# A change to a kernel

A Trainium2 kernel in raw Bass. Each change is traced through the code before it is run; then its result is given, and at the end why.

## The inputs

From the reference program:

~~~python
D_MODEL = 1024
BATCH = 1
SEQ = 1024
DEPTH = 2
DEC_BATCH = 1
DEC_SEQ = 1024
PAST_LEN = 128
N_MIXERS = 2
HEAD_DIM = 64
N_HEADS_A = 16
DILATIONS = ((128, 1), (512, 4), (2048, 16))
N_DIL = len(DILATIONS)
DIL_BLOCK_Q = 64
N_BUCKETS = 32
T5_MAX_DISTANCE = 1024
N_HEADS_B = 16
GRID_W = 64
NA_KH = 8
NA_KW = 16
NA_COL_BLOCK = 16
NA_KEY_COLS = NA_COL_BLOCK + NA_KW
N_GROUPS = 4
EXPERTS_PER_GROUP = 8
N_EXPERTS = N_GROUPS * EXPERTS_PER_GROUP
TOP_K = 2
D_EXPERT = 512
ALPHA = (2 * DEPTH) ** 0.25
BETA = (8 * DEPTH) ** -0.25
N_A_LAYERS = (DEPTH + 1) // 2
N_B_LAYERS = DEPTH // 2
LN_EPS = 1e-5
NEG_INF = -1e30
kernel_name = "hybrid_dilated_neighbourhood_hmoe_encoder"
_drawn_inputs = setup_inputs
def setup_inputs(seed: int = 0) -> dict:
    key = jax.random.key(seed)
    ks = jax.random.split(key, 17)
    f32 = jnp.float32
    def nrm(k, shape, scale):
        return jax.random.normal(k, shape, f32) * scale
    da = N_HEADS_A * HEAD_DIM
    db = N_HEADS_B * HEAD_DIM
    return {
        "x_prompt": nrm(ks[0], (BATCH, SEQ, D_MODEL), 1.0),
        "x_sample": nrm(ks[1], (DEC_BATCH, DEC_SEQ, D_MODEL), 1.0),
        "t5_table": nrm(ks[2], (N_BUCKETS, N_HEADS_A), 0.5),
        "w_qkv_a": nrm(ks[3], (N_A_LAYERS, D_MODEL, N_DIL * 3 * da), D_MODEL ** -0.5),
        "w_o_a": nrm(ks[4], (N_A_LAYERS, da, D_MODEL), BETA * da ** -0.5),
        "w_qkv_b": nrm(ks[5], (N_B_LAYERS, D_MODEL, 3 * db), D_MODEL ** -0.5),
        "w_o_b": nrm(ks[6], (N_B_LAYERS, db, D_MODEL), BETA * db ** -0.5),
        "rpb_b": nrm(ks[7], (N_B_LAYERS, N_HEADS_B, 2 * NA_KH - 1, 2 * NA_KW - 1), 0.5),
        "ln_g": 1.0 + nrm(ks[8], (DEPTH, 2, D_MODEL), 0.02),
        "ln_b": nrm(ks[9], (DEPTH, 2, D_MODEL), 0.02),
        "w_rg": nrm(ks[10], (DEPTH, D_MODEL, N_GROUPS), D_MODEL ** -0.5),
        "b_rg": nrm(ks[11], (DEPTH, N_GROUPS), 0.01),
        "w_re": nrm(ks[12], (DEPTH, D_MODEL, N_EXPERTS), D_MODEL ** -0.5),
        "b_re": nrm(ks[13], (DEPTH, N_EXPERTS), 0.01),
        "w1": nrm(ks[14], (DEPTH, N_EXPERTS, D_MODEL, D_EXPERT), D_MODEL ** -0.5),
        "w3": nrm(ks[15], (DEPTH, N_EXPERTS, D_MODEL, D_EXPERT), D_MODEL ** -0.5),
        "w2": nrm(ks[16], (DEPTH, N_EXPERTS, D_EXPERT, D_MODEL), BETA * D_EXPERT ** -0.5),
    }
def setup_inputs(seed=0):
    import zlib
    import numpy as np
    out = dict(_drawn_inputs(seed))
    spreads = {}
    factors = {'t5_table': 2.685, 'b_rg': 7.175, 'b_re': 6.652}
    for name, (base, spread) in spreads.items():
        noise = np.random.default_rng([zlib.crc32(name.encode()), seed]).standard_normal(out[name].shape)
        drawn = base * np.exp(spread * noise) if base else spread * noise
        out[name] = __import__('jax').numpy.asarray(drawn.astype(out[name].dtype))
    for name, factor in factors.items():
        out[name] = (out[name] * factor).astype(out[name].dtype)
    return out
~~~

## The kernel

This version passes the check below. Parts that the changes do not touch are left out, as marked.

~~~python
from contextlib import ExitStack, contextmanager
import math
import numpy as np
import concourse.bass as bass
from concourse import mybir
F32 = mybir.dt.float32
F32R = mybir.dt.float32r
BF16 = mybir.dt.bfloat16
I32 = mybir.dt.int32
U32 = mybir.dt.uint32
ALU = mybir.AluOpType
ACT = mybir.ActivationFunctionType
AX = mybir.AxisListType
P = 128
D = 1024
KC = D // P
# ... lines 17 to 19 left out
TILES = TOKENS // P
SEQ_TILES = SEQ // P
HALF = 512
HEADS = 16
HD = 64
PAIRS = HEADS // 2
# ... lines 26 to 35 left out
N_GROUPS = 4
# ... lines 37 to 41 left out
ALPHA = (2 * DEPTH) ** 0.25
# ... lines 43 to 84 left out
    cols = (kc[None] >= start[:, None]) & (kc[None] < start[:, None] + NA_KW)
    edge = np.where(cols, 0.0, NEG).astype(np.float32)
    t = np.arange(IN_TN) + IN_T0
    rows = (t[None] >= row[:, None] - NA_KH // 2) & (t[None] < row[:, None] + NA_KH // 2)
# ... lines 89 to 93 left out
        lo = min(max(2 * i - NA_KH // 2, 0), GRID_H - NA_KH)
        hi = min(max(2 * i + 1 - NA_KH // 2, 0), GRID_H - NA_KH) + NA_KH
# ... lines 96 to 122 left out
        self.x1 = dram("x1", (TOKENS, D))
# ... lines 124 to 129 left out
    def sem(name):
        taken.append(nc.alloc_semaphore(f"{tag}_{name}"))
        return taken[-1]
# ... lines 133 to 135 left out
def project_qkv(nc, tag, x, w, ident, classes, qT, kT, v, clear=(), bias=None):
    with ExitStack() as ctx:
        def sb(name, shape, dt=F32):
            return ctx.enter_context(nc.sbuf_tensor(f"{tag}_{name}", shape, dt))
        sem = ctx.enter_context(phase_semaphores(nc, tag))
        n_g = len(classes)
# ... lines 142 to 144 left out
        W_PARTS = 4
        WK = KC // W_PARTS
# ... lines 147 to 151 left out
        w_raw = sb("w_raw", [P, 2, KC, HALF])
# ... lines 153 to 155 left out
        ps_x = ctx.enter_context(nc.psum_tensor(f"{tag}_ps_x", [P, 2, 4, P], F32))
        ps_out = ctx.enter_context(nc.psum_tensor(f"{tag}_ps_out", [P, BANKS, HALF], F32))
        x_loaded = [sem(f"x_loaded{i}") for i in range(X_BUFS)]
        w_loaded = [sem(f"w_loaded{i}") for i in range(2)]
# ... lines 160 to 257 left out
                def load_x(i):
                    if i >= X_BUFS:
                        sp.wait_ge(x_turned, 2 * (i - X_BUFS) + 2)
                    sp.dma_start(x_rows[:, i % X_BUFS, :], x[bass.ts(i, P), :]).then_inc(x_loaded[i % X_BUFS], 16)
# ... lines 262 to 285 left out
                def turn(i):
                    pe.wait_ge(x_loaded[i % X_BUFS], 16 * (i // X_BUFS + 1))
                    for h in range(2):
                        if i >= 1:
                            pe.wait_ge(x_lo_done, 2 * (i - 1) + h + 1)
                        for k in range(4):
                            done = pe.transpose(ps_x[:, h, k, :], x_rows[:, i % X_BUFS, bass.ts(4 * h + k, P)],
                                                ident[:])
                        done.then_inc(x_turned, 1)
# ... lines 295 to 417 left out
        self.rows = ctx.enter_context(nc.sbuf_tensor("bias_rows_sb", [HEADS, N_ROW], F32))
        self.scratch, self.rpb, self.c_edge, self.c_inner = scratch, rpb, c_edge, c_inner
def bias_rows(nc, t5_table, c_bucket, rows):
    with ExitStack() as ctx:
        sem = ctx.enter_context(phase_semaphores(nc, "br"))
        table = ctx.enter_context(nc.sbuf_tensor("br_table", [N_BUCKETS + 1, HEADS], F32))
        select = ctx.enter_context(nc.sbuf_tensor("br_select", [N_BUCKETS + 1, N_ROW], F32))
        ps = ctx.enter_context(nc.psum_tensor("br_ps", [P, N_DIL, REL_ROW], F32))
# ... lines 426 to 445 left out
def dilated_attention(nc, ident, scratch):
# ... lines 447 to 462 left out
    with ExitStack() as ctx:
        def sb(name, shape, dt=F32):
            return ctx.enter_context(nc.sbuf_tensor(f"da_{name}", shape, dt))
        sem = ctx.enter_context(phase_semaphores(nc, "da"))
# ... lines 467 to 473 left out
        rows = sb("rows", [P, 2, JOBS, OROW])
        ps_s = ctx.enter_context(nc.psum_tensor("da_ps_s", [P, 4, 2, KEYS], F32))
        ps_t = ctx.enter_context(nc.psum_tensor("da_ps_t", [P, 2, 4, P], F32))
        ps_o = ctx.enter_context(nc.psum_tensor("da_ps_o", [P, 2, HALF], F32))
        padded = sem("padded")
# ... lines 479 to 482 left out
        exped = sem("exped")
# ... lines 484 to 486 left out
        stepped = sem("stepped")
# ... lines 488 to 492 left out
        with nc.Block() as block:
# ... lines 494 to 549 left out
            def _(pe):
                def scores(j):
# ... lines 552 to 557 left out
                    for head in range(2):
                        done = pe.matmul(ps_s[:, j % 4, head, 0:job["nk"]],
# ... lines 560 to 562 left out
                def transposes(j):
# ... lines 564 to 568 left out
                    for head in range(2):
                        for c in range(nc_):
                            done = pe.transpose(ps_t[:, j % 2, head * nc_ + c, :],
                                                prob[:, j % 2, head, bass.ts(c, P)], ident[:])
                    done.then_inc(turned, 1)
                def outputs(j):
# ... lines 575 to 579 left out
                    for head in range(2):
                        for c in range(nc_):
                            done = pe.matmul(ps_o[:, j % 2, bass.ts(head, V_COLS)], probT[:, j % 2, head * nc_ + c, :],
# ... lines 583 to 595 left out
            def _(dve):
                dve.memset(q_one[0:HD, :, :, 1, :], 0.0).then_inc(q_zeroed, 1)
                dve.memset(q_one[HD:P, :, :, 0, :], 0.0).then_inc(q_zeroed, 1)
                def add_bias(j):
# ... lines 600 to 606 left out
                    if j >= 3:
                        dve.wait_ge(exped, 2 * (j - 3) + 2)
                    dve.sem_inc(stepped, 1)
                    nk, col = job["nk"], job["bias"]
                    for head in range(2):
                        dve.tensor_tensor_reduce(
                            minus_s[:, j % 3, head, 0:nk], ps_s[:, j % 4, head, 0:nk],
                            bias[:, s, head, col:col + nk], -1.0, BIG, ALU.add, ALU.min,
                            rows[:, s, n, LOW + head:LOW + head + 1]).then_inc(biased, 1)
                def place(j):
# ... lines 617 to 619 left out
                    dve.tensor_copy(rows[:, u % 2, n, 0:LOW].rearrange("p (h x) -> p h x", h=2), own
# ... lines 621 to 628 left out
            def _(act):
                def store(u, g):
                    act.wait_ge(placed, u * JOBS + (g + 1) * SEQ_TILES)
                    for dst, src in out_rows(u, g):
                        act.dma_start(dst, src).then_inc(stored[u % 2], 16)
                def exps(j):
                    u, n, job = work[j]
                    for head in range(2):
# ... lines 637 to 639 left out
                        act.activation(prob[:, j % 2, head, 0:job["nk"]], minus_s[:, j % 3, head, 0:job["nk"]],
                                       ACT.Exp, bias=rows[:, u % 2, n, LOW + head:LOW + head + 1], scale=-1.0
                                       ).then_inc(exped, 1)
                def copy(j):
                    u, n, job = work[j]
                    act.wait_ge(turned, j + 1)
                    if j >= 2:
                        act.wait_ge(summed, j - 1)
                    m = 2 * job["nk"] // P
                    act.activation(probT[:, j % 2, 0:m, :], ps_t[:, j % 2, 0:m, :], ACT.Copy
                                   ).then_inc(turned_sb, 1)
                for j in range(ALL):
                    exps(j)
                    if j >= 1:
                        copy(j - 1)
                    if j >= SEQ_TILES + 5 and (j - 5) % SEQ_TILES == 0:
                        store(*divmod((j - 5) // SEQ_TILES - 1, N_DIL))
                copy(ALL - 1)
# ... lines 658 to 695 stand in the diff
        br = sb("br", [P, N_LOGITS])
        gain_sb = sb("gain", [P, D])
        shift_sb = sb("shift", [P, D])
# ... lines 699 to 711 stand in the diff
        stats = sb("stats", [P, 2, 6])
# ... lines 713 to 967 stand in the diff
            return ctx.enter_context(nc.sbuf_tensor(f"{tag}_{name}", shape, dt))
        self.logits = sb("logits", [P, TILES, N_GROUPS + N_EXPERTS])
        self.gates = sb("gates", [P, TILES, TOP_K])
        self.slots = sb("slots", [P, TILES, TOP_K], U32)
        self.table = sb("table", [1, 6, BLOCKS + 1], I32)
        (self.PACK, self.TOTAL, self.SIDE, self.FETCH, self.AHEAD, self.AFTER) = range(6)
def route_tokens(nc, tag, routing, c_iota, c_before, scratch):
    with ExitStack() as ctx:
        def sb(name, shape, dt=F32):
            return ctx.enter_context(nc.sbuf_tensor(f"{tag}_{name}", shape, dt))
        sem = ctx.enter_context(phase_semaphores(nc, tag))
        T, G, E, B = TILES, N_GROUPS, N_EXPERTS, BLOCKS + 1
        RING = 4
        iota = sb("iota", [P, B])
        before = sb("before", [P, P])
        ones = sb("ones", [P, P])
        rows = sb("rows", [P, RING, D])
        one = {n: sb(n, [P, T]) for n in ("g_max", "g_sum", "g_prob", "g_at", "max1", "at1", "max2", "at2", "gap",
                                          "gap_exp", "both", "share", "slot1", "slot2")}
        g_shift, g_exp, g_rank, g_one = (sb(n, [P, T, G]) for n in ("g_shift", "g_exp", "g_rank", "g_one"))
        masked, rank, one1, one2, both, base, picked = (sb(n, [P, T, E]) for n in (
            "masked", "rank", "one1", "one2", "chosen", "base", "picked"))
        totals, resets, running = (sb(n, [P, E, T]) for n in ("totals", "resets", "running"))
        steps = sb("steps", [P, MAX_BLOCKS_OF_ONE])
# ... lines 992 to 994 left out
        expert, change, used, new, count, side, fetch, ahead, after, none, pack = (sb(n, [1, B]) for n in (
            "expert", "change", "used", "new", "count", "side", "fetch", "ahead", "after", "none", "pack"))
        ps_before = ctx.enter_context(nc.psum_tensor(f"{tag}_ps_before", [P, T, E], F32))
        ps_total = ctx.enter_context(nc.psum_tensor(f"{tag}_ps_total", [P, T, E], F32))
        const_loaded = sem("const_loaded")
        chain = sem("chain")
        shifted = sem("shifted")
        exped = sem("exped")
# ... lines 1003 to 1007 left out
        logits, gates = routing.logits, routing.gates
# ... lines 1009 to 1014 left out
        with nc.Block() as block:
            @block.sync
            def _(sp):
                sp.dma_start(iota[:], c_iota).then_inc(const_loaded, 16)
                sp.dma_start(before[:], c_before).then_inc(const_loaded, 16)
# ... lines 1020 to 1025 left out
            def _(pool):
                pool.wait_ge(placed, 1)
                for t in range(TILES):
                    pool.wait_ge(rows_loaded[t % RING], 16 * (t // RING + 1))
                    for k in range(TOP_K):
                        pool.indirect_dma_start(
                            out=scratch.xs, out_offset=bass.IndirectOffsetOnAxis(
                                ap=routing.slots[:, t, k:k + 1], axis=0),
                            in_=rows[:, t % RING, :], in_offset=None).then_inc(scattered[t % RING], 16)
                for i in range(RING):
                    pool.wait_ge(scattered[i], 16 * TOP_K * (TILES // RING))
            @block.tensor
            def _(pe):
                pe.wait_ge(const_loaded, 32)
# ... lines 1040 to 1082 left out
                dve.tensor_tensor(o["gap"], o["max2"], o["max1"], ALU.subtract).then_inc(shifted, 1)
# ... lines 1084 to 1134 left out
def experts(nc, tag, routing, w1, w3, w2, ident, scratch):
    with ExitStack() as ctx:
        def sb(name, shape, dt=F32):
            return ctx.enter_context(nc.sbuf_tensor(f"{tag}_{name}", shape, dt))
        def ps(name, shape):
            return ctx.enter_context(nc.psum_tensor(f"{tag}_{name}", shape, F32))
        sem = ctx.enter_context(phase_semaphores(nc, tag))
        FC = D_EXPERT // P
# ... lines 1143 to 1156 left out
        ps_x = ps("ps_x", [P, 2, 4, P])
        ps_gate = ps("ps_gate", [P, D_EXPERT])
        ps_up = ps("ps_up", [P, D_EXPERT])
        ps_h = ps("ps_h", [P, FC, P])
# ... lines 1161 to 1163 left out
        x_loaded = sem("x_loaded")
# ... lines 1165 to 1191 left out
        def over_blocks(eng, body, start=1):
# ... lines 1193 to 1201 left out
                def load_x(b):
                    sp.wait_ge(x_turned, 2 * b + 2)
                    sp.dma_start(x_row[:], scratch.xs[bass.ds(b * P, P), :]).then_inc(x_loaded, 16)
# ... lines 1205 to 1248 left out
                def turn_x(b):
                    pe.wait_ge(x_loaded, 16 * b + 16)
                    for h in range(2):
                        if not first(b):
                            pe.wait_ge(x_lo, 2 * b + h - 1)
                        for k in range(4):
                            done = pe.transpose(ps_x[:, h, k, :], x_row[:, bass.ts(4 * h + k, P)], ident[:])
                        done.then_inc(x_turned, 1)
# ... lines 1257 to 1436 left out
        def sb(name, shape, dt=F32):
            return ctx.enter_context(nc.sbuf_tensor(f"{tag}_{name}", shape, dt))
        sem = ctx.enter_context(phase_semaphores(nc, tag))
        gain_sb = sb("gain", [P, D])
        shift_sb = sb("shift", [P, D])
        x1 = sb("x1", [P, RING, D])
# ... lines 1443 to 1445 left out
        stats = sb("stats", [P, 2, 6])
        mean_var = sb("mean_var", [P, 2, 2])
        power = sb("power", [P, 1])
        guess = sb("guess", [P, 2, 1])
        check, fix, rstd = (sb(n, [P, 1]) for n in ("check", "fix", "rstd"))
        centred = sb("centred", [P, D])
        x2 = sb("x2", [P, 2, D])
        ps_r = ctx.enter_context(nc.psum_tensor(f"{tag}_ps_r", [P, SETS, 2, HALF], F32))
        const_loaded = sem("const_loaded")
        x1_loaded = [sem(f"x1_loaded{i}") for i in range(RING)]
        gathered = [sem(f"gathered{i}") for i in range(RING)]
        ready = sem("ready")
        alphas_done = sem("alphas_done")
        weighted = sem("weighted")
        summed = sem("summed")
        halves = sem("halves")
        aggregated = sem("aggregated")
        var_done = sem("var_done")
        guessed = sem("guessed")
        checked = sem("checked")
        fixed = sem("fixed")
        rooted = sem("rooted")
        gained = sem("gained")
        done_rows = sem("done_rows")
        stepped = sem("stepped")
# ... lines 1471 to 1538 left out
                def measure(t):
                    u = t % 2
                    for h in range(2):
                        dve.wait_ge(summed, 2 * t + h + 1)
                        dve.bn_stats(stats[:, h, :], ps_r[:, t % SETS, h, :]).then_inc(halves, 1)
                    dve.wait_ge(halves, 2 * t + 2)
                    dve.sem_inc(stepped, 1)
                    dve.bn_aggr(mean_var[:, u, :], stats[:]).then_inc(aggregated, 1)
                    dve.wait_ge(aggregated, t + 1)
                    dve.tensor_scalar(mean_var[:, u, 1:2], mean_var[:, u, 1:2], LN_EPS, None, ALU.add
                                      ).then_inc(var_done, 1)
# ... lines 1550 to 1582 left out
        for head in range(2):
# ... lines 1584 to 1586 left out
        def sb(name, shape, dt=F32):
            return ctx.enter_context(nc.sbuf_tensor(f"ga_{name}", shape, dt))
        sem = ctx.enter_context(phase_semaphores(nc, "ga"))
# ... lines 1590 to 1596 left out
        rows = sb("rows", [P, 2, SEQ_TILES, OROW])
        ps_s = ctx.enter_context(nc.psum_tensor("ga_ps_s", [P, 2, 2, HALF], F32))
        ps_t = ctx.enter_context(nc.psum_tensor("ga_ps_t", [P, 2, 4, P], F32))
        ps_o = ctx.enter_context(nc.psum_tensor("ga_ps_o", [P, 2, HALF], F32))
# ... lines 1601 to 1604 left out
        stepped = sem("stepped")
        exped = sem("exped")
# ... lines 1607 to 1716 left out
                def store(u):
                    hp, s = units[u]
                    act.wait_ge(placed, (u + 1) * JOBS)
                    act.dma_start(scratch.o[0, bass.ts(s, SEQ), bass.ts(hp, OROW)].rearrange(
                        "(t p) n -> p t n", p=P), rows[:, s]).then_inc(stored[s], 16)
# ... lines 1722 to 1754 left out
    scratch = Scratch(nc)
    with nc.sbuf_tensor("ident", [P, P], F32) as ident:
# ... lines 1757 to 1792 left out
~~~

## The check

Each version is built for the chip and then run in the instruction-level simulator with its race detector on. The run must end, and the outputs must be finite and agree with the reference within bounds. A version can fail by a data race, a semaphore race, a deadlock, NaN or inf, wrong values, a read of memory that it has not written, or a refusal by the build. The simulator fills memory that was never written with NaN and refuses most reads of bytes that still belong to an earlier tile.

## Change 1, to the kernel above

~~~diff
--- before.py
+++ after.py
@@ -658,38 +658,23 @@
                 store(len(units) - 1, N_DIL - 1)
                 for i in range(2):
                     act.wait_ge(stored[i], 16 * N_STORE * PAIRS)
-def staged(eng, count, steps):
-    most = max(lag for lag, _ in steps)
-    first = most + (count - most) % 2
-    def turn(n):
-        for lag, fn in steps:
-            if 0 <= n - lag < count:
-                fn(n - lag, (n - lag) % 2)
-    for n in range(first):
-        turn(n)
-    with eng.Fori(0, (count - first) // 2) as i:
-        for w in range(2):
-            for lag, fn in steps:
-                fn(2 * i + (first + w - lag), (first + w - lag) % 2)
-    for n in range(count, count + most):
-        turn(n)
-def rounds(t, u):
-    return t // 2 + 1 if isinstance(t, int) else (t - u) // 2 + 1
 def first(t):
     return isinstance(t, int) and t == 0
 def row_broadcast(row):
     return bass.AP(row.tensor, row.offset, [[0, P], [1, row.shape[-1]]])
 def merge_and_norm(nc, tag, n_g, x, w_o, gain, shift, w_rg, b_rg, w_re, b_re, ident, logits, scratch):
     N_LOGITS = N_GROUPS + N_EXPERTS
-    MIX = 5 if n_g > 1 else 1
-    NORM = 8
+    W_PARTS = 4
+    WK = KC // W_PARTS
+    H_BANKS = 3
+    AHEAD = 3
     with ExitStack() as ctx:
         def sb(name, shape, dt=F32):
             return ctx.enter_context(nc.sbuf_tensor(f"{tag}_{name}", shape, dt))
         def ps(name, shape):
             return ctx.enter_context(nc.psum_tensor(f"{tag}_{name}", shape, F32))
         sem = ctx.enter_context(phase_semaphores(nc, tag))
-        w_raw = sb("w_raw", [P, 2, D])
+        w_raw = sb("w_raw", [P, KC, D])
         wo_hi = sb("wo_hi", [P, KC, D], F32R)
         wo_lo = sb("wo_lo", [P, KC, D], F32R)
         wr = sb("wr", [P, KC, P])
@@ -699,13 +684,10 @@
         o_in = sb("o_in", [P, 2, n_g, PAIRS * OROW])
         x_in = sb("x_in", [P, 2, D])
         low = sb("low", [P, HEADS])
-        gap = sb("gap", [P, n_g, HEADS])
-        part = sb("part", [P, n_g, HEADS])
-        mass = sb("mass", [P, n_g, HEADS])
+        gap, part, mass, weight = (sb(n, [P, n_g, HEADS]) for n in ("gap", "part", "mass", "weight"))
         total = sb("total", [P, HEADS])
         inverse = sb("inverse", [P, HEADS])
-        weight = sb("weight", [P, n_g, HEADS])
-        merged = sb("merged", [P, D])
+        merged = sb("merged", [P, 2, D])
         oT_hi = sb("oT_hi", [P, 2, KC, P], F32R)
         oT_lo = sb("oT_lo", [P, 2, KC, P], F32R)
         res = sb("res", [P, D])
@@ -713,255 +695,320 @@
         mean_var = sb("mean_var", [P, 2, 2])
         power = sb("power", [P, 1])
         guess = sb("guess", [P, 2, 1])
-        check = sb("check", [P, 1])
-        fix = sb("fix", [P, 1])
-        rstd = sb("rstd", [P, 1])
+        check, fix, rstd = (sb(n, [P, 1]) for n in ("check", "fix", "rstd"))
+        centred = sb("centred", [P, D])
         x1 = sb("x1", [P, 2, D])
         x1T = sb("x1T", [P, KC, P])
         ps_o = ps("ps_o", [P, 2, 4, P])
         ps_x = ps("ps_x", [P, 2, 4, P])
-        ps_h = ps("ps_h", [P, 2, HALF])
+        ps_h = ps("ps_h", [P, H_BANKS, HALF])
         ps_l = ps("ps_l", [P, P])
-        w_loaded = [sem(f"w_loaded{i}") for i in range(2)]
-        const_loaded = sem("const_loaded")
+        w_loaded = [sem(f"w_loaded{i}") for i in range(W_PARTS)]
+        norm_loaded, route_loaded = sem("norm_loaded"), sem("route_loaded")
         o_loaded = [sem(f"o_loaded{i}") for i in range(2)]
         x_loaded = [sem(f"x_loaded{i}") for i in range(2)]
-        padded = sem("padded")
-        wo_hi_done = sem("wo_hi_done")
-        wo_lo_done = sem("wo_lo_done")
-        mix = sem("mix")
-        small = sem("small")
-        stepped = sem("stepped")
-        outer = sem("outer")
-        exped = sem("exped")
-        middle = sem("middle")
-        merges = sem("merges")
-        o_turned = sem("o_turned")
-        o_hi = sem("o_hi")
-        o_lo = sem("o_lo")
-        projected = sem("projected")
-        added = sem("added")
-        normed = sem("normed")
-        guessed = sem("guessed")
-        x1_done = sem("x1_done")
-        scaled = sem("scaled")
-        x1_turned = sem("x1_turned")
-        x1T_done = sem("x1T_done")
-        routed = sem("routed")
-        logits_done = sem("logits_done")
         x1_stored = [sem(f"x1_stored{i}") for i in range(2)]
+        (padded, ready, wo_hi_done, wo_lo_done, lowest, gapped, exped, massed, totalled, inverted, weighted, scaled,
+         middle, outer, merges, o_turned, o_hi, o_lo, projected, added, halves, stepped, aggregated, var_done, guessed,
+         checked, gained, fixed, rooted, x1_done, x1_turned, x1T_done, routed, logits_done) = (sem(n) for n in (
+             "padded", "ready", "wo_hi_done", "wo_lo_done", "lowest", "gapped", "exped", "massed", "totalled",
+             "inverted", "weighted", "scaled", "middle", "outer", "merges", "o_turned", "o_hi", "o_lo", "projected",
+             "added", "halves", "stepped", "aggregated", "var_done", "guessed", "checked", "gained", "fixed", "rooted",
+             "x1_done", "x1_turned", "x1T_done", "routed", "logits_done"))
         def heads(slot, g):
             return o_in[:, slot, g].rearrange("p (a h d) -> p a h d", a=PAIRS, h=2)[:, :, :, 0:HD]
         def stat(slot, which):
             at = (LOW, HD)[which]
             return o_in[:, slot].rearrange("p g (a n) -> p g a n", n=OROW)[:, :, :, at:at + 2]
+        def by_pair(w):
+            return w.rearrange("p (a h) -> p a h", h=2)
+        def by_branch(w):
+            return w.rearrange("p g (a h) -> p g a h", h=2)
         def spread(w):
-            return w.rearrange("p (a h) -> p a h", h=2).unsqueeze(3).to_broadcast([P, PAIRS, 2, HD])
+            return by_pair(w).unsqueeze(3).to_broadcast([P, PAIRS, 2, HD])
         with nc.Block() as block:
             @block.sync
             def _(sp):
-                sp.dma_start(gain_sb[:], row_broadcast(gain)).then_inc(const_loaded, 16)
-                sp.dma_start(shift_sb[:], row_broadcast(shift)).then_inc(const_loaded, 16)
-                sp.dma_start(br[:, 0:N_GROUPS], row_broadcast(b_rg)).then_inc(const_loaded, 16)
-                sp.dma_start(br[:, N_GROUPS:], row_broadcast(b_re)).then_inc(const_loaded, 16)
-                sp.wait_ge(padded, 1)
-                sp.dma_start(wr[:, :, 0:N_GROUPS], w_rg.rearrange("(k p) n -> p k n", p=P)).then_inc(const_loaded, 16)
-                sp.dma_start(wr[:, :, N_GROUPS:N_LOGITS], w_re.rearrange("(k p) n -> p k n", p=P)
-                             ).then_inc(const_loaded, 16)
-                for k in range(KC):
-                    if k >= 2:
-                        sp.wait_ge(wo_lo_done, k - 1)
-                    sp.dma_start(w_raw[:, k % 2, :], w_o[bass.ts(k, P), :]).then_inc(w_loaded[k % 2], 16)
-                def load(t, u):
-                    sp.wait_ge(merges, t + 1)
-                    sp.dma_start(o_in[:, u], scratch.o[0:n_g, bass.ts(t, P), :].rearrange("g p n -> p g n")
-                                 ).then_inc(o_loaded[u], 16)
-                    sp.wait_ge(added, 2 * t + 2)
-                    sp.dma_start(x_in[:, u], x[bass.ts(t, P), :]).then_inc(x_loaded[u], 16)
-                staged(sp, TILES, [(0, load)])
+                def load_o(t):
+                    if t >= 2:
+                        sp.wait_ge(merges, t - 1)
+                    sp.dma_start(o_in[:, t % 2], scratch.o[0:n_g, bass.ts(t, P), :].rearrange("g p n -> p g n")
+                                 ).then_inc(o_loaded[t % 2], 16)
+                def load_x(t):
+                    if t >= 2:
+                        sp.wait_ge(added, 2 * (t - 2) + 2)
+                    sp.dma_start(x_in[:, t % 2], x[bass.ts(t, P), :]).then_inc(x_loaded[t % 2], 16)
+                load_o(0)
+                for i in range(W_PARTS):
+                    sp.dma_start(w_raw[:, WK * i:WK * i + WK, :],
+                                 w_o[WK * i * P:WK * (i + 1) * P, :].rearrange("(k p) n -> p k n", p=P)
+                                 ).then_inc(w_loaded[i], 16)
+                load_o(1)
+                load_x(0)
+                load_x(1)
+                for t in range(2, TILES + 2):
+                    if t < TILES:
+                        load_o(t)
+                    if t >= 4:
+                        load_x(t - 2)
             @block.tensor
             def _(pe):
-                pe.sem_inc(projected, 4)
-                pe.sem_inc(x1_turned, 4)
-                pe.sem_inc(routed, 1)
-                pe.wait_ge(const_loaded, 96)
-                def turn_x(t, u):
+                def turn_o(t):
+                    pe.wait_ge(merges, t + 1)
+                    for h in range(2):
+                        if t:
+                            pe.wait_ge(o_lo, 2 * (t - 1) + h + 1)
+                        for k in range(4):
+                            done = pe.transpose(ps_o[:, h, k, :], merged[:, t % 2, bass.ts(4 * h + k, P)], ident[:])
+                        done.then_inc(o_turned, 1)
+                def project(t, h):
+                    pe.wait_ge(o_lo, 2 * t + 2)
+                    bank, cols = (2 * t + h) % H_BANKS, bass.ts(h, HALF)
+                    if 2 * t + h >= H_BANKS:
+                        pe.wait_ge(added, 2 * t + h - H_BANKS + 1)
+                    for k in range(KC):
+                        if t == 0:
+                            pe.wait_ge(wo_lo_done, k // WK + 1)
+                        parts = ((oT_hi[:, t % 2, k], wo_hi[:, k, cols]), (oT_hi[:, t % 2, k], wo_lo[:, k, cols]),
+                                 (oT_lo[:, t % 2, k], wo_hi[:, k, cols]))
+                        for m, (stationary, moving) in enumerate(parts):
+                            done = pe.matmul(ps_h[:, bank, :], stationary, moving, start=(k == 0 and m == 0),
+                                             stop=(k == KC - 1 and m == 2))
+                    done.then_inc(projected, 1)
+                def turn_x(t):
                     pe.wait_ge(x1_done, t + 1)
                     for h in range(2):
-                        pe.wait_ge(x1T_done, 2 * t + h + 1)
+                        if t:
+                            pe.wait_ge(x1T_done, 2 * (t - 1) + h + 1)
                         for k in range(4):
-                            done = pe.transpose(ps_x[:, h, k, :], x1[:, u, bass.ts(4 * h + k, P)], ident[:])
+                            done = pe.transpose(ps_x[:, h, k, :], x1[:, t % 2, bass.ts(4 * h + k, P)], ident[:])
                         done.then_inc(x1_turned, 1)
-                def turn_o(t, u):
-                    pe.wait_ge(merges, t + 3)
-                    for h in range(2):
-                        pe.wait_ge(o_lo, 2 * t + h + 1)
-                        for k in range(4):
-                            done = pe.transpose(ps_o[:, h, k, :], merged[:, bass.ts(4 * h + k, P)], ident[:])
-                        done.then_inc(o_turned, 1)
-                def project(t, u):
-                    pe.wait_ge(o_lo, 2 * t + 4)
-                    pe.wait_ge(wo_lo_done, KC)
-                    for h in range(2):
-                        pe.wait_ge(added, 2 * t + h + 3)
-                        for k in range(KC):
-                            cols = bass.ts(h, HALF)
-                            parts = ((oT_hi[:, u, k], wo_hi[:, k, cols]), (oT_hi[:, u, k], wo_lo[:, k, cols]),
-                                     (oT_lo[:, u, k], wo_hi[:, k, cols]))
-                            for m, (stationary, moving) in enumerate(parts):
-                                done = pe.matmul(ps_h[:, h, :], stationary, moving, start=(k == 0 and m == 0),
-                                                 stop=(k == KC - 1 and m == 2))
-                        done.then_inc(projected, 1)
-                def route(t, u):
-                    pe.wait_ge(x1T_done, 2 * t + 4)
-                    pe.wait_ge(logits_done, t + 1)
+                def route(t):
+                    pe.wait_ge(x1T_done, 2 * t + 2)
+                    if t == 0:
+                        pe.wait_ge(route_loaded, 64)
+                    else:
+                        pe.wait_ge(logits_done, t)
                     for k in range(KC):
                         done = pe.matmul(ps_l[:], x1T[:, k, :], wr[:, k, :], start=(k == 0), stop=(k == KC - 1))
                     done.then_inc(routed, 1)
-                staged(pe, TILES, [(2, turn_x), (0, turn_o), (0, project), (2, route)])
+                turn_o(0)
+                for t in range(TILES):
+                    project(t, 0)
+                    if t + 1 < TILES:
+                        turn_o(t + 1)
+                    if t >= 2:
+                        turn_x(t - 2)
+                    project(t, 1)
+                    if t >= 2:
+                        route(t - 2)
+                for t in range(TILES - 2, TILES):
+                    turn_x(t)
+                    route(t)
             @block.scalar
             def _(act):
-                act.sem_inc(x1T_done, 2)
-                for i in range(2):
-                    act.sem_inc(x1_stored[i], 16)
-                for k in range(KC):
-                    act.wait_ge(w_loaded[k % 2], 16 * (k // 2 + 1))
-                    act.activation(wo_hi[:, k, :], w_raw[:, k % 2, :], ACT.Copy).then_inc(wo_hi_done, 1)
-                def exp(t, u):
+                def exp(t):
                     if n_g > 1:
-                        act.wait_ge(mix, MIX * t + 2)
+                        act.wait_ge(gapped, t + 1)
                         act.activation(part[:], gap[:], ACT.Exp).then_inc(exped, 1)
-                def store(t, u):
-                    act.wait_ge(x1_done, t + 1)
-                    act.dma_start(scratch.x1[bass.ts(t, P), :], x1[:, u, :]).then_inc(x1_stored[u], 16)
-                def copy_x(t, u):
-                    for h in range(2):
-                        act.wait_ge(x1_turned, 2 * t + h + 5)
-                        act.wait_ge(routed, t + 1)
-                        act.activation(x1T[:, 4 * h:4 * h + 4, :], ps_x[:, h], ACT.Copy).then_inc(x1T_done, 1)
-                def hi(t, u):
+                def scale(t):
+                    if n_g > 1:
+                        act.wait_ge(weighted, t + 1)
+                        for g in (0, 2):
+                            for head in range(HEADS):
+                                rows = heads(t % 2, g)[:, head // 2, head % 2, :]
+                                done = act.activation(rows, rows, ACT.Copy, scale=weight[:, g, head:head + 1])
+                        done.then_inc(scaled, 1)
+                def hi(t):
                     for h in range(2):
                         act.wait_ge(o_turned, 2 * t + h + 1)
-                        act.wait_ge(projected, 2 * t + 2)
-                        act.activation(oT_hi[:, u, 4 * h:4 * h + 4, :], ps_o[:, h], ACT.Copy).then_inc(o_hi, 1)
-                staged(act, TILES, [(0, exp), (2, store), (2, copy_x), (0, hi)])
+                        if t >= 2:
+                            act.wait_ge(projected, 2 * (t - 2) + 2)
+                        act.activation(oT_hi[:, t % 2, 4 * h:4 * h + 4, :], ps_o[:, h], ACT.Copy).then_inc(o_hi, 1)
+                def copy_x(t):
+                    for h in range(2):
+                        act.wait_ge(x1_turned, 2 * t + h + 1)
+                        if t:
+                            act.wait_ge(routed, t)
+                        act.activation(x1T[:, 4 * h:4 * h + 4, :], ps_x[:, h], ACT.Copy).then_inc(x1T_done, 1)
+                def store(t):
+                    act.wait_ge(x1_done, t + 1)
+                    act.dma_start(scratch.x1[bass.ts(t, P), :], x1[:, t % 2, :]).then_inc(x1_stored[t % 2], 16)
+                act.dma_start(gain_sb[:], row_broadcast(gain)).then_inc(norm_loaded, 16)
+                act.dma_start(shift_sb[:], row_broadcast(shift)).then_inc(norm_loaded, 16)
+                act.dma_start(br[:, 0:N_GROUPS], row_broadcast(b_rg)).then_inc(route_loaded, 16)
+                act.dma_start(br[:, N_GROUPS:], row_broadcast(b_re)).then_inc(route_loaded, 16)
+                act.wait_ge(padded, 1)
+                act.dma_start(wr[:, :, 0:N_GROUPS], w_rg.rearrange("(k p) n -> p k n", p=P)).then_inc(route_loaded, 16)
+                act.dma_start(wr[:, :, N_GROUPS:N_LOGITS], w_re.rearrange("(k p) n -> p k n", p=P)
+                              ).then_inc(route_loaded, 16)
+                exp(0)
+                scale(0)
+                for i in range(W_PARTS):
+                    ks = slice(WK * i, WK * i + WK)
+                    act.wait_ge(w_loaded[i], 16)
+                    act.activation(wo_hi[:, ks, :], w_raw[:, ks, :], ACT.Copy).then_inc(wo_hi_done, 1)
+                hi(0)
+                for t in range(1, AHEAD):
+                    exp(t)
+                    scale(t)
+                for t in range(TILES):
+                    if t >= 1:
+                        store(t - 1)
+                    if t + AHEAD < TILES:
+                        exp(t + AHEAD)
+                        scale(t + AHEAD)
+                    if t + 1 < TILES:
+                        hi(t + 1)
+                    if t >= 2:
+                        copy_x(t - 2)
+                store(TILES - 1)
+                for t in range(TILES - 2, TILES):
+                    copy_x(t)
                 for i in range(2):
-                    act.wait_ge(x1_stored[i], 16 * (TILES // 2 + 1))
+                    act.wait_ge(x1_stored[i], 16 * (TILES // 2))
             @block.gpsimd
             def _(pool):
-                pool.memset(power[:], -0.5).then_inc(scaled, 1)
-                pool.wait_ge(scaled, 1)
-                pool.wait_ge(const_loaded, 96)
-                def weigh_middle(t, u):
-                    if n_g > 1:
-                        pool.wait_ge(mix, MIX * t + 5)
-                        pool.tensor_tensor(heads(u, 1), heads(u, 1), spread(weight[:, 1, :]), ALU.mult
-                                           ).then_inc(middle, 1)
-                def guess_root(t, u):
-                    pool.wait_ge(normed, NORM * t + 4)
-                    pool.tensor_tensor(guess[:, u], mean_var[:, u, 1:2], power[:], ALU.pow).then_inc(guessed, 1)
-                def affine(t, u):
-                    pool.wait_ge(normed, NORM * t + 8)
-                    pool.tensor_tensor(x1[:, u], x1[:, u], gain_sb[:], ALU.mult).then_inc(scaled, 1)
-                    pool.wait_ge(scaled, t + 2)
-                    pool.tensor_tensor(x1[:, u], x1[:, u], shift_sb[:], ALU.add).then_inc(x1_done, 1)
-                staged(pool, TILES, [(0, weigh_middle), (1, guess_root), (1, affine)])
+                pool.memset(power[:], -0.5).then_inc(ready, 1)
+                pool.wait_ge(ready, 1)
+                for t in range(TILES):
+                    pool.wait_ge(var_done, t + 1)
+                    pool.tensor_tensor(guess[:, t % 2], mean_var[:, t % 2, 1:2], power[:], ALU.pow).then_inc(guessed, 1)
             @block.vector
             def _(dve):
-                dve.sem_inc(merges, 2)
-                dve.sem_inc(o_lo, 2)
-                dve.sem_inc(added, 4)
-                dve.sem_inc(logits_done, 1)
-                dve.memset(wr[:], 0.0).then_inc(padded, 1)
-                dve.wait_ge(const_loaded, 96)
-                for k in range(KC):
-                    dve.wait_ge(wo_hi_done, k + 1)
-                    dve.tensor_tensor(wo_lo[:, k, :], w_raw[:, k % 2, :], wo_hi[:, k, :].bitcast(F32), ALU.subtract
-                                      ).then_inc(wo_lo_done, 1)
-                def mix_branches(t, u):
-                    dve.wait_ge(o_loaded[u], 16 * rounds(t, u))
-                    dense = merged[:].rearrange("p (a h d) -> p a h d", a=PAIRS, h=2)
+                def dense(t):
+                    return merged[:, t % 2].rearrange("p (a h d) -> p a h d", a=PAIRS, h=2)
+                def merged_free(t):
+                    if t >= 2:
+                        dve.wait_ge(o_turned, 2 * (t - 2) + 2)
+                def weigh_first(t):
+                    u = t % 2
+                    dve.wait_ge(o_loaded[u], 16 * (t // 2 + 1))
                     if n_g == 1:
-                        dve.reciprocal(weight[:, 0, :].rearrange("p (a h) -> p a h", h=2), stat(u, 1)[:, 0]
-                                       ).then_inc(mix, 1)
-                        dve.wait_ge(mix, t + 1)
-                        if not first(t):
-                            dve.wait_ge(o_turned, 2 * t)
-                        dve.tensor_tensor(dense, heads(u, 0), spread(weight[:, 0, :]), ALU.mult).then_inc(merges, 1)
+                        dve.reciprocal(by_pair(weight[:, 0, :]), stat(u, 1)[:, 0]).then_inc(weighted, 1)
+                        dve.wait_ge(weighted, t + 1)
+                        merged_free(t)
+                        dve.tensor_tensor(dense(t), heads(u, 0), spread(weight[:, 0, :]), ALU.mult).then_inc(merges, 1)
                         return
-                    base = MIX * t
-                    dve.tensor_reduce(low[:].rearrange("p (a h) -> p a h", h=2),
-                                      stat(u, 0).rearrange("p g a h -> p a h g"), AX.X, ALU.min).then_inc(mix, 1)
-                    dve.wait_ge(mix, base + 1)
-                    dve.tensor_tensor(gap[:].rearrange("p g (a h) -> p g a h", h=2),
-                                      low[:].rearrange("p (a h) -> p a h", h=2).unsqueeze(1).to_broadcast(
-                                          [P, n_g, PAIRS, 2]), stat(u, 0), ALU.subtract).then_inc(mix, 1)
+                    dve.tensor_reduce(by_pair(low[:]), stat(u, 0).rearrange("p g a h -> p a h g"), AX.X, ALU.min
+                                      ).then_inc(lowest, 1)
+                    dve.wait_ge(lowest, t + 1)
+                    dve.tensor_tensor(by_branch(gap[:]), by_pair(low[:]).unsqueeze(1).to_broadcast([P, n_g, PAIRS, 2]),
+                                      stat(u, 0), ALU.subtract).then_inc(gapped, 1)
+                def weigh_rest(t):
+                    if n_g == 1:
+                        return
+                    u = t % 2
                     dve.wait_ge(exped, t + 1)
-                    dve.tensor_tensor(mass[:].rearrange("p g (a h) -> p g a h", h=2),
-                                      part[:].rearrange("p g (a h) -> p g a h", h=2), stat(u, 1), ALU.mult
-                                      ).then_inc(mix, 1)
-                    dve.wait_ge(mix, base + 3)
-                    dve.tensor_reduce(total[:], mass[:].rearrange("p g h -> p h g"), AX.X, ALU.add).then_inc(mix, 1)
-                    dve.wait_ge(mix, base + 4)
-                    dve.reciprocal(inverse[:], total[:]).then_inc(small, 1)
-                    dve.wait_ge(small, 3 * t + 1)
+                    dve.tensor_tensor(by_branch(mass[:]), by_branch(part[:]), stat(u, 1), ALU.mult).then_inc(massed, 1)
+                    dve.wait_ge(massed, t + 1)
+                    dve.tensor_reduce(total[:], mass[:].rearrange("p g h -> p h g"), AX.X, ALU.add
+                                      ).then_inc(totalled, 1)
+                    dve.wait_ge(totalled, t + 1)
+                    dve.reciprocal(inverse[:], total[:]).then_inc(inverted, 1)
+                    dve.wait_ge(inverted, t + 1)
                     dve.tensor_tensor(weight[:], part[:], inverse[:].unsqueeze(1).to_broadcast([P, n_g, HEADS]),
-                                      ALU.mult).then_inc(mix, 1)
-                    dve.wait_ge(mix, base + 5)
-                    dve.tensor_tensor(heads(u, 0), heads(u, 0), spread(weight[:, 0, :]), ALU.mult)\
-                       .then_inc(small, 1)
-                    dve.tensor_tensor(heads(u, 2), heads(u, 2), spread(weight[:, 2, :]), ALU.mult)\
-                       .then_inc(small, 1)
-                    dve.wait_ge(small, 3 * t + 3)
-                    if not first(t):
-                        dve.wait_ge(o_turned, 2 * t)
-                    dve.tensor_tensor(dense, heads(u, 0), heads(u, 2), ALU.add).then_inc(outer, 1)
+                                      ALU.mult).then_inc(weighted, 1)
+                    dve.wait_ge(weighted, t + 1)
+                    dve.tensor_tensor(heads(u, 1), heads(u, 1), spread(weight[:, 1, :]), ALU.mult).then_inc(middle, 1)
+                def blend(t):
+                    if n_g == 1:
+                        return
+                    u = t % 2
+                    dve.wait_ge(scaled, t + 1)
+                    merged_free(t)
+                    dve.wait_ge(middle, t + 1)
+                    dve.tensor_tensor(dense(t), heads(u, 0), heads(u, 1), ALU.add).then_inc(outer, 1)
                     dve.wait_ge(outer, t + 1)
-                    dve.wait_ge(middle, t + 1)
-                    dve.tensor_tensor(dense, dense, heads(u, 1), ALU.add).then_inc(merges, 1)
-                def add_residual(t, u):
-                    dve.wait_ge(x_loaded[u], 16 * rounds(t, u))
-                    if not first(t):
-                        dve.wait_ge(normed, NORM * t)
-                    for h in range(2):
-                        dve.wait_ge(projected, 2 * t + h + 5)
-                        dve.scalar_tensor_tensor(out=res[:, bass.ts(h, HALF)], in0=x_in[:, u, bass.ts(h, HALF)],
-                                                 scalar=ALPHA, in1=ps_h[:, h, :], op0=ALU.mult, op1=ALU.add
-                                                 ).then_inc(added, 1)
-                def lo(t, u):
+                    dve.tensor_tensor(dense(t), dense(t), heads(u, 2), ALU.add).then_inc(merges, 1)
+                def lo(t):
                     for h in range(2):
                         dve.wait_ge(o_hi, 2 * t + h + 1)
-                        at = (slice(None), u, slice(4 * h, 4 * h + 4))
+                        at = (slice(None), t % 2, slice(4 * h, 4 * h + 4))
                         dve.tensor_tensor(oT_lo[at], ps_o[:, h], oT_hi[at].bitcast(F32), ALU.subtract
                                           ).then_inc(o_lo, 1)
-                def norm(t, u):
-                    base = NORM * t
+                def add_residual(t):
+                    dve.wait_ge(x_loaded[t % 2], 16 * (t // 2 + 1))
+                    if t:
+                        dve.wait_ge(gained, t)
                     for h in range(2):
-                        dve.wait_ge(added, 2 * t + h + 5)
-                        dve.bn_stats(stats[:, h, :], res[:, bass.ts(h, HALF)]).then_inc(normed, 1)
-                    dve.wait_ge(normed, base + 2)
+                        dve.wait_ge(projected, 2 * t + h + 1)
+                        dve.scalar_tensor_tensor(out=res[:, bass.ts(h, HALF)], in0=x_in[:, t % 2, bass.ts(h, HALF)],
+                                                 scalar=ALPHA, in1=ps_h[:, (2 * t + h) % H_BANKS, :], op0=ALU.mult,
+                                                 op1=ALU.add).then_inc(added, 1)
+                def measure(t):
+                    u = t % 2
+                    for h in range(2):
+                        dve.wait_ge(added, 2 * t + h + 1)
+                        dve.bn_stats(stats[:, h, :], res[:, bass.ts(h, HALF)]).then_inc(halves, 1)
+                    dve.wait_ge(halves, 2 * t + 2)
                     dve.sem_inc(stepped, 1)
-                    dve.bn_aggr(mean_var[:, u, :], stats[:]).then_inc(normed, 1)
-                    dve.wait_ge(normed, base + 3)
+                    dve.bn_aggr(mean_var[:, u, :], stats[:]).then_inc(aggregated, 1)
+                    dve.wait_ge(aggregated, t + 1)
                     dve.tensor_scalar(mean_var[:, u, 1:2], mean_var[:, u, 1:2], LN_EPS, None, ALU.add
-                                      ).then_inc(normed, 1)
+                                      ).then_inc(var_done, 1)
+                def centre(t):
+                    u = t % 2
                     dve.wait_ge(guessed, t + 1)
                     dve.scalar_tensor_tensor(out=check[:], in0=mean_var[:, u, 1:2], scalar=guess[:, u],
-                                             in1=guess[:, u], op0=ALU.mult, op1=ALU.mult).then_inc(normed, 1)
-                    dve.wait_ge(normed, base + 5)
-                    dve.tensor_scalar(fix[:], check[:], -0.5, 1.5, ALU.mult, ALU.add).then_inc(normed, 1)
-                    dve.wait_ge(normed, base + 6)
-                    dve.tensor_tensor(rstd[:], guess[:, u], fix[:], ALU.mult).then_inc(normed, 1)
-                    dve.wait_ge(normed, base + 7)
-                    dve.wait_ge(x1_stored[u], 16 * rounds(t, u))
-                    dve.wait_ge(x1_turned, 2 * t + 2)
-                    dve.tensor_scalar(x1[:, u], res[:], mean_var[:, u, 0:1], rstd[:], ALU.subtract, ALU.mult
-                                      ).then_inc(normed, 1)
-                def keep_logits(t, u):
-                    dve.wait_ge(routed, t + 2)
-                    at = logits[:, t] if isinstance(t, int) else logits[:, bass.ds(t, 1)].rearrange("p a n -> p (a n)")
-                    dve.tensor_tensor(at, ps_l[:, 0:N_LOGITS], br[:], ALU.add).then_inc(logits_done, 1)
-                staged(dve, TILES, [(0, mix_branches), (1, add_residual), (0, lo), (1, norm), (3, keep_logits)])
+                                             in1=guess[:, u], op0=ALU.mult, op1=ALU.mult).then_inc(checked, 1)
+                    if t:
+                        dve.wait_ge(x1_done, t)
+                    else:
+                        dve.wait_ge(norm_loaded, 32)
+                    dve.scalar_tensor_tensor(out=centred[:], in0=res[:], scalar=mean_var[:, u, 0:1], in1=gain_sb[:],
+                                             op0=ALU.subtract, op1=ALU.mult).then_inc(gained, 1)
+                def finish(t):
+                    u = t % 2
+                    dve.wait_ge(checked, t + 1)
+                    dve.tensor_scalar(fix[:], check[:], -0.5, 1.5, ALU.mult, ALU.add).then_inc(fixed, 1)
+                    dve.wait_ge(fixed, t + 1)
+                    dve.tensor_tensor(rstd[:], guess[:, u], fix[:], ALU.mult).then_inc(rooted, 1)
+                    dve.wait_ge(rooted, t + 1)
+                    dve.wait_ge(gained, t + 1)
+                    if t >= 2:
+                        dve.wait_ge(x1_stored[u], 16 * (t // 2))
+                        dve.wait_ge(x1_turned, 2 * (t - 2) + 2)
+                    dve.scalar_tensor_tensor(out=x1[:, u], in0=centred[:], scalar=rstd[:], in1=shift_sb[:],
+                                             op0=ALU.mult, op1=ALU.add).then_inc(x1_done, 1)
+                def keep_logits(t):
+                    dve.wait_ge(routed, t + 1)
+                    dve.tensor_tensor(logits[:, t], ps_l[:, 0:N_LOGITS], br[:], ALU.add).then_inc(logits_done, 1)
+                dve.memset(wr[:], 0.0).then_inc(padded, 1)
+                weigh_first(0)
+                weigh_rest(0)
+                blend(0)
+                for i in range(W_PARTS):
+                    ks = slice(WK * i, WK * i + WK)
+                    dve.wait_ge(wo_hi_done, i + 1)
+                    dve.tensor_tensor(wo_lo[:, ks, :], w_raw[:, ks, :], wo_hi[:, ks, :].bitcast(F32), ALU.subtract
+                                      ).then_inc(wo_lo_done, 1)
+                lo(0)
+                dve.wait_ge(route_loaded, 64)
+                for t in range(1, AHEAD):
+                    weigh_first(t)
+                    weigh_rest(t)
+                    blend(t)
+                for t in range(TILES + 1):
+                    if t >= 1:
+                        add_residual(t - 1)
+                        measure(t - 1)
+                    if t + AHEAD < TILES:
+                        weigh_first(t + AHEAD)
+                    if t >= 1:
+                        centre(t - 1)
+                    if t + AHEAD < TILES:
+                        weigh_rest(t + AHEAD)
+                    if t >= 1:
+                        finish(t - 1)
+                    if t + 1 < TILES:
+                        lo(t + 1)
+                    if t + AHEAD < TILES:
+                        blend(t + AHEAD)
+                    if t >= 3:
+                        keep_logits(t - 3)
+                for t in range(TILES - 2, TILES):
+                    keep_logits(t)
 class Routing:
     def __init__(self, ctx, nc, tag):
         def sb(name, shape, dt=F32):
~~~

### Trace

1. The diff, in order.
- `staged` and `rounds` are removed; the loops of `merge_and_norm` are unrolled in Python. `first` stays.
- Constants: `MIX`, `NORM` go; `W_PARTS=4`, `WK=2`, `H_BANKS=3`, `AHEAD=3` come.
- SBUF: `w_raw` [P,KC,D], `merged` [P,2,D], `centred` new; `weight` and others regrouped.
- PSUM: `ps_h` grows to 3 banks.
- Semaphores: counters split, one per purpose; pre-increments removed.
- SP: `load_o`, `load_x`, four weight DMAs. PE: new order. ACT: constant DMAs, `scale`. Pool: only `pow`. DVE: blend, centre and finish rewritten.

2. PSUM space. `ps_o` [P,2,4,P] is 4 KiB, 2 banks; `ps_x` 2; `ps_h` 3; `ps_l` 512 bytes, within one bank. The sum is 8 banks, 14.5 KiB. `ps_l` comes last, at the start of bank 7. It fits.

3. SBUF space, per partition, n_g=3. w_raw 32 KiB; wo_hi 32; wo_lo 32; wr 4; br 144 B; gain 4; shift 4. For o_in, OROW is on an omitted line; `rows[..., 0:LOW]` is split into two heads, and `stat` takes `at:at+2` at LOW and with HD inside each row. If a head occupies HD+1 columns, OROW is about 132, making o_in 2*3*8*132*4 = 25344 B.
Then x_in 8 KiB; merged 8; oT_hi 8; oT_lo 8; res 4; centred 4; x1 8; x1T 4. KiB total: 96+4+8+24.75+8+8+16+4+4+8+4 = 184.75, plus small tiles near 1.2 KiB, ident 0.5 and logits at most 16*36*4 = 2.25 KiB. About 189 KiB of roughly 208; gates and slots are small. TILES is BATCH plus DEC_BATCH sequences of 1024 over 128, so 16. The size of `table` needs BLOCKS, which is on an omitted line; bias rows could matter, but on a [HEADS,N_ROW] row no total can be formed.

4. `stat(slot, 1)`: `at=(LOW,HD)[1]`, columns HD and HD+1. This helper is unchanged, while `heads` rearranges `(a h d)` over PAIRS*OROW. Both are context lines. Thus d is OROW/2 and `[0:HD]` the values. The stat columns differ from `heads` ranges: does scaling overwrite a LOW or mass column? Head 1 begins at OROW/2 = 66, after 64 and 65. No overlap when LOW is beyond both.

5. SP order. load_o(0), four weights, load_o(1), load_x(0), load_x(1), then t=2: load_o(2) waits merges>=1; t=3: load_o(3) merges>=2; t=4: load_o(4) merges>=3, load_x(2) added>=2. t=15: load_o(15), load_x(13) added>=24. t=16: load_x(14); t=17: load_x(15) added>=28. All x tiles are loaded.
Does prefetch starve? DVE prologue blends tiles 0,1,2: tile 2 needs load_o(2), needing merges 1. Good. DVE at t=0 weighs 3: merges>=2. t=1: add_residual(0), needs x 0, and weigh_first(4) needs load_o(4), merges>=3, reached. load_x(2) is needed by add_residual(2) at DVE t=3. Before it SP must pass load_o(4), and load_o(5) comes after load_x(2). Fine.
Same-slot DMAs: load_o(2) follows merges 1, which follows completion of load_o(0). One increment in flight per semaphore.

6. o_in slot reuse: do all readers finish at merges t+1? `merges` is the last add reading heads 0,1,2 products; `outer` waited first. stat reads in gap and mass precede through `massed` and `gapped`. ACT scaling ended by `scaled`. Closed. For n_g=1, the reciprocal read is waited by `weighted`.

7. Merge prologue and deadlock. merged_free(2) waits o_turned>=2, from PE turn_o(0), which needs merges>=1 and only waits nothing else at t=0. Good. DVE blend(3), t=0, waits o_turned>=4: turn_o(1), issued after PE project(0,0), needing o_lo>=2 (DVE lo(0), before) and wo_lo_done up to 4. turn_o(1) waits o_lo>=1,2. Good.
DVE t=0 order: weigh_first(3), weigh_rest(3) waits exped>=4: ACT t=0 exp(3) after hi(0). ACT then scale(3) waits weighted>=4, given by weigh_rest(3). DVE next lo(1) waits o_hi>=3; ACT hi(1) after scale(3), needs o_turned>=3: PE turn_o(1). Fine. blend(3) last.

8. DVE t=1: add_residual(0) waits projected>=2; project(0,1) comes after turn_o(1); bank 1, no added wait. Fine. centre(0) waits guessed, norm_loaded. finish(0) x1_done=1. lo(2) waits o_hi for 2: ACT t=1: store(0) waits x1_done>=1, exp(4) waits gapped 5 (weigh_first(4) issued before centre), scale(4), hi(2). hi(2) waits o_turned>=5 and projected>=2. PE t=1: project(1,0) needs o_lo>=4, bank 2; turn_o(2) merges>=3, o_lo>=3. Good. blend(4) waits o_turned>=6, same turn.

9. PE t=2: project(2,0): o_lo>=6 from lo(2), bank 4%3=1, wait added>=2 (2*2+0-3+1). Chunk 1 used bank 1: right. project(1,1): chunk 3, bank 0, added>=1. At PE t=2 turn_o(3), turn_x(0) waits x1_done>=1. project(2,1), bank 2, added>=3: DVE t=2 add_residual(1), chunk 2, done. add_residual(1) needs projected>=4. route(0) waits x1T_done>=2: ACT copy_x(0) at ACT t=2, after store(1), exp(5), scale(5), hi(3). hi(3) needs o_turned>=8, turn_o(3), projected>=4. store(1) needs finish(1), in DVE t=2. DVE lo(3) follows; turn_o(3) needs o_lo>=5,6. No cycle. keep_logits(0) at DVE t=3 waits routed 1, after add_residual(2), which needs projected 6. All earlier than route(0) or independent; ACT reaches copy_x(0) in its t=2. Fine.

10. Tail. PE t=15: project(15,0), no turn_o(16), turn_x(13), project(15,1), route(13) waits logits_done>=13, i.e. keep_logits(12), DVE t=15. DVE t=16: add_residual(15) projected 32, before route. keep_logits(13) at t=16; then 14, 15. ACT t=15: store(14) needs x1_done 15, which DVE t=15 gives; copy_x(13); then store(15), finish(15) waits x1_stored[1]>=112 and x1_turned>=28, turn_x(13), issued by PE before project(15,1). Then copy_x(14), copy_x(15). route(14) needs logits_done 14. turn_x(15) waits x1T_done>=29,30. Ends with x1_stored 128 each, 8 stores. Closed.

11. x1_stored counts: tile 2 waits 16 (t//2=1). Tile 15 waits 112 = 7 stores. The store of t+2 cannot be issued before finish(t+2), so no mixed increments.

12. Scratch WARs on DVE. `gap` overwritten by weigh_first(t+1) while ACT exp(t) reads: exped waited in weigh_rest(t). `part` rewritten by exp(t+1), which waits gapped t+2; is weight(t)'s read of `part` finished? DVE waited weighted t+1. `weight` overwritten in weigh_rest(t+1): ACT scale(t) readers covered by blend(t)'s scaled wait; middle waited also. For AHEAD interleaving, blend(t+3) ends an iteration before the next weigh. `low`: gap read then next tensor_reduce: the exp chain covers it. `stats` rewritten: aggregated waited. `mass`, `total` are covered. With n_g=1, `weight[:,0]` rewritten by weigh_first(t+1) while the multiply reading it may be in flight: in the first iteration weigh_first(1), weigh_rest(1) and blend(1) return; does anything wait on merges(t)? weigh_first(2): reciprocal follows after o_loaded[0]>=32, needing merges>=1, not 2. In the prologue weigh_first(1) ends with the multiply (merges 2) and weigh_first(2) starts with a reciprocal into `weight`. Is that WAR covered? DVE instructions on one engine are in order, and the skill page's VectorE text says a next operation does not start until the pipe empties unless not held; its hazard concerns reads after writes. The old code had the same pair, not adjacent: multiply then, via lo and wait o_hi (through o_turned, merges), ordered. The new one has no such chain.

13. Is a same-engine WAR judged a race? Other adjacent pairs give evidence. `fix[:]` written in finish(t+1) after rstd(t): waited by rooted. `check` rewritten in centre(t+1) after fixed wait. `rstd` rewritten after its x1 read: centre(t+1) waits x1_done. `res` rewritten after `gained`. The author waits everywhere. Yet VectorE is strict FIFO and streams its reads ahead of a later instruction's writes; the Trainium skill reports staleness only for read-after-write. `dve.sem_inc(stepped, 1)` before `bn_aggr` looks like a builder need. Still, the printed code spends waits on exactly this kind: `if t: dve.wait_ge(gained, t)` before `res` is rewritten, and `dve.wait_ge(x1_done, t)` before `centred` is. The removed code waited `normed, NORM * t` for the same purpose. The pair on `weight` has none. By numbers: multiply(1) posts merges=2; the reciprocal of tile 2 waits only `o_loaded[0]>=32`, and load_o(2) waited merges>=1. Nothing before the write implies merges=2.

14. Remaining places. PE and PSUM: `ps_o` bank h is read by ACT, then DVE after `o_hi`, and rewritten after `o_lo`; no two engines share it. `ps_x` waits `x1T_done`, `ps_l` waits `logits_done`. oT slots: hi(t) waits projected 2t-2, and lo(t) follows hi(t). x1T: copy_x(t) waits routed t. Pool's `guess[:, u]` reuse is two tiles apart, behind `var_done`. `wr` is zeroed before its DMAs (`padded`), and 64 counts all four `route_loaded` DMAs. Constants: `gain_sb`, `shift_sb` at norm_loaded 32. Legal operands: Pool touches SBUF only; each `scalar_tensor_tensor` has at most one PSUM input.

15. Weighing. Counts, slots, banks and the queue orders close on every trip, and the three-branch layer is ordered throughout. The one uncovered pair is in the single-branch layer: `weight` read by the multiply of tile 1 and rewritten by the reciprocal of tile 2, adjacent on VectorE with no wait on `merges`. The removed order put `lo` and its `o_hi` wait between them. The forecast is a data race there, tempered by in-order issue, which may be counted as ordering.

Verdict before the run: it fails with a data race (chance of passing: 42 in 100).

### Result

The version deadlocked.

~~~text
DeadlockException: Deadlock detected!
simulate(): machine quiescent with 24 timeline(s) still parked — deadlock:
  core 0 I-21340: parked on SemWait { wait: SyncWait { sync_type: semaphore, id: 132, ant_name: Some("a_mn_added"), wait_mode: sem_ge_imm, wait_value: Some(4), wait_reg: None }, receive_overhead_ns: 0 }
  core 0 I-21536: parked on SemWait { wait: SyncWait { sync_type: semaphore, id: 130, ant_name: Some("a_mn_o_lo"), wait_mode: sem_ge_imm, wait_value: Some(6), wait_reg: None }, receive_overhead_ns: 12 }
  core 0 I-22906: parked on SemWait { wait: SyncWait { sync_type: semaphore, id: 142, ant_name: Some("a_mn_x1_done"), wait_mode: sem_ge_imm, wait_value: Some(1), wait_reg: None }, receive_overhead_ns: 4 }
  core 0 I-23544: parked on SemWait { wait: SyncWait { sync_type: semaphore, id: 136, ant_name: Some("a_mn_var_done"), wait_mode: sem_ge_imm, wait_value: Some(2), wait_reg: None }, receive_overhead_ns: 35 }
[cut]
~~~

## Trying a fix

The message is cut and prints no VectorE line. ScalarE waits for `a_mn_x1_done` 1 in `store(0)`, at its t=1. `a_mn_var_done` 2 is Pool's next tile, so VectorE is likely in its own t=1, past `measure(0)`. There `weigh_rest(4)` waits for `exped` 5, which `exp(4)` supplies, but ScalarE has `exp(4)` behind `store(0)`. `x1_done` 1 comes from `finish(0)`, behind `weigh_rest(4)`: a cycle. `lo(2)` also stands behind it, so TensorE waits in `project(2, 0)` for `o_lo` 6; `add_residual(1)` stands behind it too, so SP's `load_x(3)` waits for `added` 4. The change put `store(t - 1)` first. The repair can issue `exp(t + AHEAD)` and `scale(t + AHEAD)` before that wait; moving the store keeps VectorE's interleaving. The other printed `store` calls follow no such pair.

~~~diff
--- before.py
+++ after.py
@@ -854,9 +854,9 @@
                     scale(t)
                 for t in range(TILES):
-                    if t >= 1:
-                        store(t - 1)
                     if t + AHEAD < TILES:
                         exp(t + AHEAD)
                         scale(t + AHEAD)
+                    if t >= 1:
+                        store(t - 1)
                     if t + 1 < TILES:
                         hi(t + 1)
~~~

`exp(t + AHEAD)` now needs only `weigh_first`, and `scale(t + AHEAD)` only `weigh_rest`, both before `finish(t - 1)`. The store then gets `x1_done`, and `hi(t + 1)` needs only `turn_o(t + 1)` and earlier projections. Tile t+1 is finished only after the store of tile t-1, so store counts stay. The remaining risk is a race that the deadlock hid: the single-branch `weight` rewrite without a wait on `merges`, or the one increment after 32 scalings. Chance of passing: 73 in 100.

The patched version failed with a data race.

~~~text
RaceCondition: Single-core race (core 0)
WRITE(b_mn_weight) without proper synchronization with prior op READ(b_mn_weight) which is DVE instruction #4278, but this WRITE is only synchronized with DVE instructions through #4277.
Prior Instruction I-40485 : DVE TensorTensor wait:S[b_mn_weighted]>=2 out=[dt.float32@b_mn_merged_set+1024:[[2048, 128], [1, 1024]]] in=[dt.float32@b_mn_o_in_set+1056:[[2112, 128], [66, 16], [1, 64]], dt.float32@b_mn_weight_set:[[16, 128], [1, 16], [0, 64]]] op=AluOpType.mult  update:S[b_mn_merges]++1
Current Instruction I-40487 : DVE Reciprocal wait:S[b_mn_o_loaded0]>=32 out=[dt.float32@b_mn_weight_set:[[16, 128], [1, 16]]] in=[dt.float32@b_mn_o_in_set+64:[[2112, 128], [132, 8], [1, 2]]]  update:S[b_mn_weighted]++1
~~~

### A second try, on top of the first

The first fault is gone: the run now passes the cycle of the three-branch layer, and a race that the deadlock hid shows in the single-branch one. It is the pair in steps 12, 13 and 15 of the trace. I-40485 is the multiply of tile 1: it waits for `b_mn_weighted` 2, reads `b_mn_weight` and posts `merges` 2. I-40487 is the reciprocal of tile 2: it waits only for `b_mn_o_loaded0` 32, which follows `merges` 1, and rewrites `b_mn_weight`. VectorE is thus known complete only through #4277, while the reader is #4278. Queue order does not satisfy the detector. In the main loop nothing before the reciprocal of tile t implies `merges` t either. The repair must supply that wait on every tile after the first; a wait before `reciprocal` covers prologue and loop.

~~~diff
--- before.py
+++ after.py
@@ -886,4 +886,6 @@
                     dve.wait_ge(o_loaded[u], 16 * (t // 2 + 1))
                     if n_g == 1:
+                        if t:
+                            dve.wait_ge(merges, t)
                         dve.reciprocal(by_pair(weight[:, 0, :]), stat(u, 1)[:, 0]).then_inc(weighted, 1)
                         dve.wait_ge(weighted, t + 1)
~~~

Tile t-1's multiply posts `merges` t, so the reciprocal that rewrites `weight` now follows its last reader. That multiply stands earlier in the same queue and needs nothing later, so no cycle is added, and no count or space changes. The other rewritten tiles of the single-branch path are shared with the three-branch layer, which this run got through. What remains is a fault later in the single-branch layer or wrong values at the end. Chance of passing: 90 in 100.

The patched version passed the check.

The passing run confirms the two patches together, and the run between them shows the first alone ending the deadlock; the patched version was not run on a chip. They cure both orders and keep the change. The store is issued later, and the reciprocals of tiles 2 and 3 now wait for the multiply just before them. For tile 1 the new wait adds nothing, since `lo(0)` already implies `merges` 1. The second try's sentence that nothing in the main loop implies `merges` t is too broad. It holds for tile 3, at t=0. From tile 4 on, `measure(t - 1)` stands between the multiply and the next reciprocal, and its waits on `added`, `halves` and `aggregated` are for VectorE instructions later in the queue than that multiply. The message counts such a wait as covering all VectorE instructions through the one waited for. The code shows no other place to mend.

## Why change 1 failed

Waits on each engine stand in program order, as the printed code has them; the removed ScalarE schedule called `exp` ahead of `store`. The second fault's rule comes from the check: a VectorE rewrite of what VectorE has read needs a wait (or an explicit drain) that covers the last read, which `lo` and its `o_hi` wait once supplied. The deadlock would hang a chip as well; the Trainium skill's hang page names unsatisfiable semaphore waits as a usual cause.

The trace in hindsight. Step 8 went wrong. It wrote "store(0) waits x1_done>=1, exp(4) waits gapped 5", yet went from centre(0) to "finish(0) x1_done=1" without `weigh_rest(t + AHEAD)`, which the DVE loop prints between them. Its wait on `exped` was checked in step 7 for tile 3 only, where ACT has no store ahead.

Step 9 repeated the error: `store(1)` needs `finish(1)`, behind `weigh_rest(5)` and `exped` >= 6, while `exp(5)` follows `store(1)`. Step 15's claim that the queue orders close is therefore false.

The missing order on `weight` in steps 12 and 13 is real, and the check reported it once the deadlock was gone, so in-order issue did not count as ordering there. Step 15's "The one uncovered pair" is too narrow: the multiply of tile 2 ends the prologue, and at t=0 `weigh_first(3)` follows it, waiting only for `o_loaded[1]` >= 32, whose load waited for `merges` >= 2 and not 3. From tile 4 on, the waits in `measure` cover the multiply; the patched version orders the two open pairs with `dve.wait_ge(merges, t)`. The Trainium skill reports staleness for a read after a write, so harm from this rewrite on a chip is unclear.

To carry over. When a software pipeline is reordered on several engines, write out every call of the first steady pass on each queue, including the prefetch for the later tile. For each blocking wait, check that its producer does not stand behind a wait on this same queue's later work. A buffer rewritten on the engine that read it also needs a wait that covers the last read, or an explicit drain; on VectorE, a wait for a later compute instruction of the same queue (not a `sem_inc`) covers it too.
